# A change to a kernel

A Trainium2 kernel in Tile. Each change is traced through the code before it is run; then its result is given, and at the end why.

## The inputs

From the reference program:

~~~python
D_MODEL = 2048
BATCH = 1
SEQ = 256
DEPTH = 2
HEAD_DIM = 64
SGU_WIDTH = D_MODEL // 2
N_SGU_HEADS = SGU_WIDTH // HEAD_DIM
SGU_HEAD_DIM = SGU_WIDTH // N_SGU_HEADS
CHUNK = 128
ATTN_WIDTH = D_MODEL - SGU_WIDTH
N_Q_HEADS = ATTN_WIDTH // HEAD_DIM
N_KV_HEADS = 4
GROUP = N_Q_HEADS // N_KV_HEADS
WINDOW = 128
BLOCK = 128
NUM_BUCKETS = 32
MAX_DISTANCE = 128
IN_WIDTH = 2 * SGU_WIDTH + N_Q_HEADS * HEAD_DIM + 2 * N_KV_HEADS * HEAD_DIM
D_FF = -(-8 * D_MODEL // (3 * 256)) * 256
EPS = 1e-6
NEG_INF = -1e30
kernel_name = "hybrid_sgu_swa_sink_trunk"
_drawn_inputs = setup_inputs
def setup_inputs(seed: int = 0) -> dict:
    key = jax.random.key(seed)
    ks = jax.random.split(key, 20)
    f32 = jnp.float32
    nrm = lambda k, shape, sc: jax.random.normal(k, shape, f32) * sc
    gain = lambda k, shape: 1.0 + 0.02 * jax.random.normal(k, shape, f32)
    return {
        "x": jax.random.normal(ks[0], (BATCH, SEQ, D_MODEL), f32),
        "rel_bias": nrm(ks[1], (NUM_BUCKETS, N_Q_HEADS), 0.1),
        "norm1_g": gain(ks[2], (DEPTH, D_MODEL)),
        "w_in": nrm(ks[3], (DEPTH, D_MODEL, IN_WIDTH), D_MODEL ** -0.5),
        "sgu_norm_g": gain(ks[4], (DEPTH, N_SGU_HEADS, SGU_HEAD_DIM)),
        "sgu_w": nrm(ks[5], (DEPTH, N_SGU_HEADS, CHUNK, CHUNK), CHUNK ** -0.5),
        "sgu_b": gain(ks[6], (DEPTH, N_SGU_HEADS, CHUNK)),
        "q_norm_g": gain(ks[7], (DEPTH, HEAD_DIM)),
        "k_norm_g": gain(ks[8], (DEPTH, HEAD_DIM)),
        "sinks": nrm(ks[9], (DEPTH, N_Q_HEADS), 0.5),
        "out_norm_a": gain(ks[10], (DEPTH, SGU_WIDTH)),
        "out_norm_b": gain(ks[11], (DEPTH, ATTN_WIDTH)),
        "w_out": nrm(ks[12], (DEPTH, D_MODEL, D_MODEL), D_MODEL ** -0.5),
        "norm2_g": gain(ks[13], (DEPTH, D_MODEL)),
        "w_gate": nrm(ks[14], (DEPTH, D_MODEL, D_FF), D_MODEL ** -0.5),
        "w_up": nrm(ks[15], (DEPTH, D_MODEL, D_FF), D_MODEL ** -0.5),
        "w_down": nrm(ks[16], (DEPTH, D_FF, D_MODEL), D_FF ** -0.5),
    }
def setup_inputs(seed=0):
    import zlib
    import numpy as np
    out = dict(_drawn_inputs(seed))
    spreads = {}
    factors = {'sgu_norm_g': 7.437,
     'sgu_b': 4.959,
     'q_norm_g': 4.72,
     'k_norm_g': 4.646,
     'out_norm_a': 3.962,
     'out_norm_b': 3.755,
     'norm2_g': 3.852,
     'sinks': 5.55}
    for name, (base, spread) in spreads.items():
        noise = np.random.default_rng([zlib.crc32(name.encode()), seed]).standard_normal(out[name].shape)
        drawn = base * np.exp(spread * noise) if base else spread * noise
        out[name] = __import__('jax').numpy.asarray(drawn.astype(out[name].dtype))
    for name, factor in factors.items():
        out[name] = (out[name] * factor).astype(out[name].dtype)
    return out
~~~

## The kernel

This version passes the check below.

~~~python
import itertools
import math
from contextlib import ExitStack
import numpy as np
import concourse.bass as bass
import concourse.tile as tile
from concourse import mybir
from concourse.masks import make_identity
from concourse._compat import with_exitstack
F32 = mybir.dt.float32
F32R = mybir.dt.float32r
BF16 = mybir.dt.bfloat16
AF = mybir.ActivationFunctionType
ALU = mybir.AluOpType
AX = mybir.AxisListType
PSUM = bass.MemoryType.PSUM
P = 128
D = 2048
SEQ = 256
NTOK = SEQ // P
L = 2
HD = 64
NH = 16
NKV = 4
GRP = NH // NKV
WIN = 128
NBUCKET = 32
MAXDIST = 128
SW = 1024
DFF = 5632
NB = 512
KT = D // P
EPS = 1e-6
NEG = -1e30
NI = 3584 // NB
NFF = DFF // NB
ND = D // NB
S_BLOCKS = (1, 2, 3, 4, 5, 6, 7, 8, 9, 10)
GU_BLOCKS = tuple(b for b in range(NFF) if b not in S_BLOCKS)
CHUNK = (2, 3)
ACT_TILES = 8
HALVES = 30 * len(S_BLOCKS)
STD_UNITS = 8 * NFF + 16 * len(GU_BLOCKS)
TAIL = 16
WARM = 12
UNIT_AT = (7, 10, 13, 16, 20, 24)
KV_NORM = (13, 0)
Q_STEPS = 30
Q_FROM = 6
Q_UNITS = (18, 24)
Q1_AT = 6
SPATIAL_AT = ((5, 8), (6, 9))
U_AT = (((3, 6), (2, 3)), ((2, 6), (2, 3)))
END_AT = (((22, 26), (30, 32)), ((26, 28), (30, 32)))
C_G1 = 0
C_G2 = C_G1 + KT
C_GA = C_G2 + KT
C_GB = C_GA + KT // 2
C_SB = C_GB + KT // 2
C_SK = C_SB + NH
C_QG = C_SK + NH
C_KG = C_QG + 1
C_L = C_KG + 1
@with_exitstack
def trunk(ctx, tc, x, xt, w_in, w_q, w_out, w_gate, w_up, w_down, sgu_w, sgu_g, consts,
          band, out):
    nc = tc.nc
    cp = ctx.enter_context(tc.tile_pool(name="cp", bufs=1))
    wp = ctx.enter_context(tc.tile_pool(name="wp", bufs=1))
    tp = ctx.enter_context(tc.tile_pool(name="tp", bufs=8))
    zp = ctx.enter_context(tc.tile_pool(name="zp", bufs=8))
    ap = ctx.enter_context(tc.tile_pool(name="ap", bufs=2))
    sp = ctx.enter_context(tc.tile_pool(name="sp", bufs=4))
    pa = ctx.enter_context(tc.tile_pool(name="pa", bufs=5, space=PSUM))
    pd = ctx.enter_context(tc.tile_pool(name="pd", bufs=2, space=PSUM))
    pm = ctx.enter_context(tc.tile_pool(name="pm", bufs=1, space=PSUM))
    def f(t):
        return t.bitcast(F32)
    def raw_load(src, parts=1):
        raw = wp.tile([P, 2, NB], F32, tag="raw", name="raw", bufs=7)
        n = 2 // parts
        for i in range(parts):
            nc.sync.dma_start(raw[:, i * n : (i + 1) * n, :], src[:, i * n : (i + 1) * n, :])
        return raw
    def split2(raw):
        wh = wp.tile([P, 2, NB], F32R, tag="wh", name="wh", bufs=5)
        wl = wp.tile([P, 2, NB], F32R, tag="wl", name="wl", bufs=4)
        step = 2 if clock[0] > 1 else 1
        for j in range(0, 2, step):
            src = raw[:, j : j + step, :]
            nc.scalar.copy(wh[:, j : j + step, :], src)
            nc.vector.tensor_tensor(
                wl[:, j : j + step, :], src, f(wh[:, j : j + step, :]), ALU.subtract
            )
        return wh, wl
    clock = [0]
    serial = itertools.count()
    pending = []
    def later(delay, fn):
        pending.append((clock[0] + delay, next(serial), fn))
    def tick(w=1.0):
        clock[0] += w
        due = sorted((e for e in pending if e[0] <= clock[0]), key=lambda e: e[:2])
        pending[:] = [e for e in pending if e[0] > clock[0]]
        for e in due:
            e[2]()
    def new_acc(pool=pa, tag="acc"):
        return [pool.tile([P, NB], F32, tag=tag, name=f"{tag}{t}") for t in range(NTOK)]
    turns = itertools.count()
    solo = [False]
    def small_ps(shape, name):
        if solo[0]:
            return pm.tile(shape, F32, tag="sm", name=name)
        pool, tag = ((pm, "sm"), (pd, "dacc"), (pd, "dacc"), (pa, "acc"))[next(turns) % 4]
        return pool.tile(shape, F32, tag=tag, name=name)
    def mm3(acc, ah, al, wh, wl, first, last, again=False):
        nc.tensor.matmul(acc, ah, wh, start=first, stop=False, skip_group_check=again)
        nc.tensor.matmul(acc, ah, wl, start=False, stop=False, skip_group_check=again)
        nc.tensor.matmul(acc, al, wh, start=False, stop=last, skip_group_check=again)
    def unit(src, acts, acc, first, last, again=False):
        raw = raw_load(src, 2 if clock[0] < 4 else 1)
        wh, wl = split2(raw)
        for j in range(2):
            act, aj = acts[j]
            for t in range(NTOK):
                ts = slice(t * P, (t + 1) * P)
                mm3(
                    acc[t], act[:, 0, aj, ts], act[:, 1, aj, ts], wh[:, j, :], wl[:, j, :],
                    first and j == 0, last and j == 1, again,
                )
        tick()
    def product(srcs, pairs):
        acc = new_acc(pd, "dacc") if solo[0] else new_acc()
        n = len(srcs)
        for i, src in enumerate(srcs):
            unit(src, [(pairs[i], 0), (pairs[i], 1)], acc, i == 0, i == n - 1)
            yield
        return acc
    def run(steps, each=lambda: None):
        while True:
            try:
                next(steps)
            except StopIteration as e:
                return e.value
            each()
    cst = cp.tile([P, L, C_L], F32, tag="cst", name="cst")
    nc.sync.dma_start(cst, consts)
    junk = zp.tile([P, NB], BF16, tag="z", name="junk")
    nc.vector.memset(junk, 1.0)
    heat = small_ps([P, NB], "heat")
    for i in range(WARM):
        nc.tensor.matmul(heat, junk[:, :P], junk, start=i == 0, stop=i == WARM - 1)
    mhalf = cp.tile([P, 16], F32, tag="mhalf", name="mhalf")
    nc.vector.memset(mhalf, -0.5)
    tab = cp.tile([P, 16], F32, tag="tab", name="tab")
    nc.scalar.copy(tab, mhalf)
    ident = cp.tile([P, P], F32, tag="ident", name="ident")
    make_identity(nc, ident)
    def small(shape, name):
        return sp.tile(shape, F32, tag=name, name=name)
    anchor = [None]
    def inv_rms(ss, n, width):
        ms = small([P, n], f"ms{n}")
        nc.vector.tensor_scalar(ms, ss, 1.0 / width, EPS, ALU.mult, ALU.add)
        r = small([P, n], f"ir{n}")
        anchor[0] = nc.gpsimd.tensor_tensor(r, ms, mhalf[:, :n], ALU.pow)
        return r
    def split_gain(ps, lay, col, tag):
        pair = tp.tile([P, 2, 2, SEQ], F32R, tag=tag, name=tag)
        for j in range(2):
            g = cst[:, lay, col + j : col + j + 1]
            nc.scalar.activation(pair[:, 0, j, :], ps[:, j, :], AF.Copy, scale=g)
            nc.vector.scalar_tensor_tensor(
                pair[:, 1, j, :], ps[:, j, :], g, f(pair[:, 0, j, :]), ALU.mult, ALU.subtract
            )
        return pair
    def transpose_pair(blocks, ps=None):
        ps = small_ps([P, 2, SEQ], "ps_t") if ps is None else ps
        for j in range(2):
            for t in range(NTOK):
                nc.tensor.transpose(
                    ps[:, j, t * P : (t + 1) * P], blocks[t][:, j * P : (j + 1) * P], ident
                )
        return ps
    def sum_sq(dst, src):
        void = zp.tile([P, NB], BF16, tag="z", name="void")
        nc.scalar.activation(void[:, : src.free_size()], src, AF.Square, accum_out=dst)
    def finish_rms(ss, width):
        tot = small([P, NTOK], "tot")
        nc.vector.tensor_reduce(tot, ss, AX.X, ALU.add)
        r = inv_rms(tot, NTOK, width)
        return [r[:, t : t + 1] for t in range(NTOK)]
    def head_inv(zs, n, then):
        sqs = []
        for z in zs:
            sq = zp.tile([P, NB], F32, tag="z", name="sq")
            nc.scalar.activation(sq[:, : n * HD], z, AF.Square)
            sqs.append(sq)
        def power():
            ss = small([P, NTOK * n], f"hs{n}")
            for t, sq in enumerate(sqs):
                nc.vector.tensor_reduce(
                    ss[:, t * n : (t + 1) * n],
                    sq[:, : n * HD].rearrange("p (h d) -> p h d", d=HD), AX.X, ALU.add,
                )
            r = inv_rms(ss, NTOK * n, HD)
            later(1.5, lambda: then([r[:, t * n : (t + 1) * n] for t in range(NTOK)]))
        later(1, power)
    def bc(a, n):
        return a.unsqueeze(2).to_broadcast([P, a.shape[1], n])
    xres = cp.tile([P, NTOK, D], F32, tag="xres", name="xres")
    pairs1 = []
    ss1 = small([P, NTOK, ND], "ss4")
    def gained(ps, lay, col):
        g = zp.tile([P, 2, SEQ], F32, tag="z", name="g")
        for j in range(2):
            nc.scalar.activation(
                g[:, j, :], ps[:, j, :], AF.Copy, scale=cst[:, lay, col + j : col + j + 1]
            )
        return g
    def extend(g, pool, tag):
        q = g.rearrange("p j (t c) -> p (j t) c", t=NTOK)
        e = zp.tile([P, 4, P], F32, tag="z", name="e")
        nc.vector.tensor_tensor(
            e[:, 0:2, :], q[:, 0::3, :], q[:, 1:2, :].to_broadcast([P, 2, P]), ALU.subtract
        )
        nc.vector.scalar_tensor_tensor(
            e[:, 2, :], e[:, 0, :], -1.0, q[:, 3, :], ALU.mult, ALU.subtract
        )
        nc.vector.scalar_tensor_tensor(
            e[:, 3, :], e[:, 2, :], -1.0, q[:, 2, :], ALU.mult, ALU.subtract
        )
        x = pool.tile([P, 2, 4, P], F32R, tag=tag, name="ext", bufs=8)
        nc.scalar.copy(x[:, 0], e)
        nc.vector.tensor_tensor(x[:, 1], e, f(x[:, 0]), ALU.subtract)
        return x
    def combine(ps, lay, col, ext):
        g = gained(ps, lay, col)
        pair = tp.tile([P, 2, 2, SEQ], F32R, tag="hT", name="hT")
        nc.scalar.copy(pair[:, 0], g)
        nc.vector.tensor_tensor(pair[:, 1], g, f(pair[:, 0]), ALU.subtract)
        ext.append(extend(g, ap, "big"))
        return pair
    def seven(src, pairs, ext, out, end=lambda sg: None):
        bank = [pa.tile([P, NB], F32, tag="acc", name=f"m{i}") for i in range(5)]
        def s_unit(raw, m, i, op, first, last):
            wh, wl = split2(raw)
            for j in range(2):
                ah, al = (op(2 * i + j, h) for h in range(2))
                mm3(
                    bank[m], ah, al, wh[:, j, :], wl[:, j, :], first and j == 0,
                    last and j == 1, m in (0, 2),
                )
            tick(0.5)
        def a_op(k, t):
            return lambda p, h: pairs[p][:, h, k, t * P : (t + 1) * P]
        def e_op(n):
            return lambda p, h: ext[p][:, h, n, :]
        kept = []
        for i in range(4):
            b11 = raw_load(src(0, 0, i))
            b12 = raw_load(src(0, 1, i))
            b22 = raw_load(src(1, 1, i))
            t2 = ap.tile([P, 2, NB], F32, tag="spt", name="t2", bufs=4)
            first, last = i == 0, i == 3
            s_unit(b11, 0, i, a_op(0, 0), first, last)
            yield
            nc.vector.tensor_tensor(b11, b11, b12, ALU.add)
            nc.vector.tensor_tensor(t2, b11, b22, ALU.add)
            s_unit(b11, 1, i, e_op(1), first, last)
            yield
            nc.vector.tensor_tensor(b12, b12, b22, ALU.add)
            s_unit(t2, 3, i, e_op(2), first, last)
            nc.gpsimd.dma_start(t2, src(1, 0, i), accum_op=ALU.add)
            yield
            s_unit(b22, 4, i, e_op(3), first, last)
            yield
            s_unit(b12, 2, i, e_op(0), first, last)
            yield
            kept.append(t2)
        m0, c12, c21, c22 = (
            zp.tile([P, NB], F32, tag="z", name=v) for v in ("m0", "c12", "c21", "c22")
        )
        nc.scalar.copy(m0, bank[0])
        nc.vector.tensor_tensor(m0, bank[3], m0, ALU.add)
        yield
        def add(out, x, y):
            nc.vector.tensor_tensor(out, x, y, ALU.add)
        steps = {
            0: lambda: add(c21, bank[2], m0),
            1: lambda: (nc.scalar.copy(bank[2], c21), add(c12, bank[1], m0)),
            2: lambda: (add(c22, bank[1], c21), add(c12, bank[4], c12)),
            5: lambda: out(0, bank[0], m0, c12),
        }
        for i in range(8):
            if i < 4:
                s_unit(raw_load(src(1, 0, i)), 0, i, a_op(1, 0), False, i == 3)
            else:
                s_unit(kept[i - 4], 2, i - 4, a_op(1, 1), False, i == 7)
            yield
            steps.get(i, lambda: None)()
        later(1, lambda: out(1, bank[2], c21, c22))
        end([m0, c21])
        yield
    def q_product(lay, pairs, ext):
        q = {"k": 0}
        q["steps"] = seven(
            lambda r, c, i: w_q[lay, c, i, r], pairs, ext, lambda *a: q["out"](*a)
        )
        return q
    def q_to(q, share):
        while q["k"] < min(share, 1) * Q_STEPS:
            solo[0] = True
            next(q["steps"])
            q["k"] += 1
            solo[0] = q["k"] < Q_STEPS
    ext1 = []
    def first_pair(p, pairs=pairs1, ext=ext1):
        xr = zp.tile([P, 2, SEQ], F32, tag="z", name="xr")
        nc.sync.dma_start(xr, xt[:, 2 * p : 2 * p + 2, :])
        pairs.append(split_gain(xr, 0, C_G1 + 2 * p, "hT"))
        later(1.5, lambda: ext.append(extend(gained(xr, 0, C_G1 + 2 * p), tp, "aT")))
    def load_x(t, h, ss=ss1):
        c = slice(h * D // 2, (h + 1) * D // 2)
        nc.sync.dma_start(xres[:, t, c], x[t * P : (t + 1) * P, c])
        for n in range(2 * h, 2 * h + 2):
            sum_sq(ss[:, t, n : n + 1], xres[:, t, n * NB : (n + 1) * NB])
    for p in range(2):
        first_pair(p)
    for p in range(2, KT // 2):
        later(p - 1, lambda p=p: first_pair(p))
    for i in range(2 * NTOK):
        later(8 + 3 * i, lambda i=i: load_x(i // 2, i % 2))
    now_q = q_product(0, pairs1, ext1)
    for lay in range(L):
        layer = {}
        def begin(lay=lay, layer=layer, ss1=ss1):
            layer["rstd1"] = finish_rms(ss1, D)
            nsink = small([P, NH], "nsink")
            nc.vector.tensor_scalar(nsink, cst[:, lay, C_SK : C_SK + NH], -1.0, None, ALU.mult)
            layer["nsink"] = nsink
            nr = small([P, NTOK], "nr")
            layer["nrstd1"] = [nr[:, t : t + 1] for t in range(NTOK)]
            for t in range(NTOK):
                nc.vector.tensor_scalar(
                    layer["nrstd1"][t], layer["rstd1"][t], -1.0, None, ALU.mult
                )
        zkv = []
        kT = zp.tile([P, 2, SEQ], F32, tag="z", name="kT")
        def kv_norm(acc, lay=lay, layer=layer, zkv=zkv, kT=kT):
            kd = []
            zz = ap.tile([P, NTOK, NB], F32, tag="big", name="zkv", bufs=8)
            for t in range(NTOK):
                zkv.append(zz[:, t])
                if lay > 0:
                    nc.scalar.activation(zz[:, t], acc[t], AF.Copy, scale=layer["rstd1"][t])
                else:
                    nc.scalar.copy(zz[:, t], acc[t])
            def scaled(inv):
                for t in range(NTOK):
                    k = zp.tile([P, NKV, HD], F32, tag="z", name="k")
                    kin = zkv[t][:, : NKV * HD].rearrange("p (h d) -> p h d", d=HD)
                    nc.vector.tensor_tensor(k, kin, bc(inv[t], HD), ALU.mult)
                    kd.append(k.rearrange("p h d -> p (h d)"))
            def to_T():
                ps = transpose_pair(kd)
                nc.scalar.activation(kT, ps, AF.Copy, scale=cst[:, lay, C_KG : C_KG + 1])
            def norm():
                if lay == 0:
                    for t in range(NTOK):
                        nc.scalar.mul(zkv[t], zkv[t], layer["rstd1"][t])
                head_inv([z[:, : NKV * HD] for z in zkv], NKV, scaled)
                later(5, to_T)
            later(KV_NORM[lay], norm)
        qT = [
            ap.tile([P, 4, SEQ], F32, tag="big", name=f"qT{b}", bufs=8) for b in range(2)
        ]
        qz = ([], [])
        def q_out(t, psum, z, c, layer=layer, qz=qz):
            nc.scalar.activation(z, psum, AF.Copy, scale=layer["rstd1"][t])
            qz[0].append(z)
            qz[1].append(c)
        def q_norm(b, lay=lay, layer=layer, qT=qT, qz=qz):
            qn = qz[b]
            if b == 1:
                for t in range(NTOK):
                    nc.scalar.mul(qn[t], qn[t], layer["nrstd1"][t])
            def scaled(inv):
                for t in range(NTOK):
                    z3 = qn[t].rearrange("p (h d) -> p h d", d=HD)
                    nc.vector.tensor_tensor(z3, z3, bc(inv[t], HD), ALU.mult)
            head_inv(qn, 8, scaled)
            def to_T(c):
                ps = transpose_pair([qn[t][:, 2 * c * P : (2 * c + 2) * P] for t in range(NTOK)])
                nc.scalar.activation(
                    qT[b][:, 2 * c : 2 * c + 2, :], ps, AF.Copy,
                    scale=cst[:, lay, C_QG : C_QG + 1],
                )
            for c in range(2):
                later(3 + 2 * c, lambda c=c: to_T(c))
        ssb = small([P, NTOK, 2], "ssb")
        ob = {}
        bias = {}
        pairs_b = [None] * NKV
        def load_bias(g, bias=bias):
            bt = ap.tile([P, GRP, SEQ], F32, tag="big", name="bias", bufs=8)
            nc.gpsimd.dma_start(bt, band[g])
            bias[g] = bt
        def attend(gp, t, i0, n, zkv=zkv, kT=kT, qT=qT, ob=ob, bias=bias, layer=layer):
            nk = (t + 1) * P
            nh = 2 * n
            isl = slice(i0, i0 + n)
            nsink = layer["nsink"].rearrange("p (g i) -> p g i", i=GRP)[:, 2 * gp : 2 * gp + 2, isl]
            s = ap.tile([P, 2, n, nk], F32, tag="spt", name="s", bufs=4)
            ps = [small_ps([P, n, nk], f"ps_s{r}") for r in range(2)]
            for i in range(n):
                for r in range(2):
                    rows = slice(HD * r, HD * r + HD)
                    nc.tensor.matmul(
                        ps[r][:, i, :], qT[gp][rows, i0 + i, t * P : (t + 1) * P], kT[rows, gp, :nk],
                        start=True, stop=True,
                    )
            for r in range(2):
                nc.vector.scalar_tensor_tensor(
                    s[:, r], ps[r], 1.0 / math.sqrt(HD), bias[2 * gp + r][:, isl, SEQ - nk :],
                    ALU.mult, ALU.add,
                )
            def row(name):
                return small([P, 2 * GRP], name)[:, :nh].rearrange("p (r i) -> p r i", r=2)
            m, nm, es, den, rden = (row(v) for v in ("m", "nm", "es", "den", "rden"))
            nc.vector.tensor_reduce(m, s, AX.X, ALU.max)
            nc.vector.scalar_tensor_tensor(nm, m, -1.0, nsink, ALU.mult, ALU.min)
            nc.vector.tensor_tensor(es, nm, nsink, ALU.subtract)
            def exps():
                for r in range(2):
                    for i in range(n):
                        nc.scalar.activation(
                            s[:, r, i], s[:, r, i], AF.Exp, bias=nm[:, r, i : i + 1],
                            accum_out=den[:, r, i : i + 1],
                        )
                nc.scalar.activation(es, es, AF.Exp)
            s8 = s.rearrange("p r i (b k) -> p (r i b) k", k=P)
            pts = []
            def turn():
                pt = ap.tile([P, 8, P], F32, tag="spt", name="pt", bufs=4)
                pts.append(pt)
                for half in range(2):
                    pst = small_ps([P, 4, P], "ps_p")
                    for i in range(4):
                        nc.tensor.transpose(pst[:, i, :], s8[:, 4 * half + i, :], ident)
                    nc.scalar.copy(pt[:, 4 * half : 4 * half + 4], pst)
            def weigh():
                pt = pts[0]
                nc.vector.tensor_tensor(rden, den, es, ALU.add)
                nc.vector.reciprocal(rden, rden)
                pv = small_ps([P, 2, n, HD], "ps_v")
                for r in range(2):
                    cols = slice((NKV + 2 * gp + r) * HD, (NKV + 2 * gp + r + 1) * HD)
                    for i in range(n):
                        for b in range(t + 1):
                            nc.tensor.matmul(
                                pv[:, r, i], pt[:, (r * n + i) * (t + 1) + b, :], zkv[b][:, cols],
                                start=b == 0, stop=b == t,
                            )
                if (gp, t) not in ob:
                    ob[gp, t] = zp.tile([P, NB], F32, tag="z", name="ob")
                o4 = ob[gp, t].rearrange("p (r i d) -> p r i d", r=2, d=HD)[:, :, isl]
                nc.vector.tensor_tensor(
                    o4, pv, rden.unsqueeze(3).to_broadcast([P, 2, n, HD]), ALU.mult
                )
            later(1, exps)
            later(2.95, turn)
            later(5, weigh)
        def attend_end(gp, r, lay=lay, ob=ob, ssb=ssb, pairs_b=pairs_b):
            if r == 0:
                for t in range(NTOK):
                    sum_sq(ssb[:, t, gp : gp + 1], ob[gp, t])
            g = 2 * gp + r
            ps = transpose_pair([ob[gp, t][:, r * 2 * P : (r + 1) * 2 * P] for t in range(NTOK)])
            pairs_b[g] = split_gain(ps, lay, C_GB + 2 * g, "aT")
        gate = {}
        def v_gate(b, acc, lay=lay, layer=layer, gate=gate):
            wm = ap.tile([P, 8, P], F32, tag="big", name="wm", bufs=8)
            with tc.issue_after(layer["anchor"].ins):
                nc.gpsimd.dma_start(wm, sgu_w[lay, :, 8 * b : 8 * b + 8, :])
            nc.gpsimd.affine_select(
                out=wm, in_=wm, pattern=[[0, 8], [1, P]], compare_op=ALU.is_ge, fill=0.0,
                base=0, channel_multiplier=-1,
            )
            gb = zp.tile([P, NB], F32, tag="z", name="gb")
            nc.gpsimd.dma_start(gb, sgu_g[lay, b * NB : (b + 1) * NB].partition_broadcast(P))
            v = ap.tile([P, NTOK, NB], F32, tag="big", name="v", bufs=8)
            vh = v.rearrange("p c (h d) -> p h c d", d=HD)
            gate[b] = v
            def spatial(half):
                hs = slice(4 * half, 4 * half + 4)
                ps = small_ps([P, 4, NTOK, HD], "ps_g")
                for h in range(4):
                    nc.tensor.matmul(
                        ps[:, h], wm[:, 4 * half + h, :], vh[:, 4 * half + h],
                        start=True, stop=True,
                    )
                sb = cst[:, lay, C_SB + 8 * b + 4 * half : C_SB + 8 * b + 4 * half + 4]
                for t in range(NTOK):
                    nc.vector.tensor_tensor(vh[:, hs, t], ps[:, :, t], bc(sb, HD), ALU.add)
            for t in range(NTOK):
                nc.scalar.activation(v[:, t], acc[t], AF.Gelu, scale=layer["rstd1"][t])
            def scaled(inv):
                for t in range(NTOK):
                    v3 = v[:, t].rearrange("p (h d) -> p h d", d=HD)
                    nc.vector.tensor_tensor(v3, v3, bc(inv[t], HD), ALU.mult)
                    nc.vector.tensor_tensor(v[:, t], v[:, t], gb, ALU.mult)
            head_inv([v[:, t] for t in range(NTOK)], 8, scaled)
            for half in range(2):
                later(SPATIAL_AT[lay][half], lambda half=half: spatial(half))
        ssa = small([P, NTOK, 2], "ssa")
        pairs_a = []
        def u_gated(b, acc, lay=lay, layer=layer, gate=gate, ssa=ssa, pairs_a=pairs_a):
            us = []
            for t in range(NTOK):
                u = zp.tile([P, NB], F32, tag="z", name="u")
                nc.scalar.activation(u, acc[t], AF.Gelu, scale=layer["rstd1"][t])
                us.append(u)
            def gated():
                for t, u in enumerate(us):
                    nc.vector.tensor_tensor(u, u, gate[b][:, t], ALU.mult)
            def squares():
                for t, u in enumerate(us):
                    sum_sq(ssa[:, t, b : b + 1], u)
            later(1, gated)
            later(2, squares)
            def to_T(c):
                ps = transpose_pair([us[t][:, 2 * c * P : (2 * c + 2) * P] for t in range(NTOK)])
                pairs_a.append(split_gain(ps, lay, C_GA + 4 * b + 2 * c, "aT"))
            for c in range(2):
                later(U_AT[lay][b][c], lambda c=c: to_T(c))
        def norm_block(n, ss, pairs, lay, col, ext=None):
            def to_T(c):
                lo = n * NB + 2 * c * P
                ps = pm.tile([P, 2, SEQ], F32, tag="sm", name="ps_n")
                transpose_pair([xres[:, t, lo : lo + 2 * P] for t in range(NTOK)], ps)
                at = col + 4 * n + 2 * c
                pairs.append(
                    split_gain(ps, lay, at, "hT") if ext is None else combine(ps, lay, at, ext)
                )
            for c in range(2):
                later(2 + c, lambda c=c: to_T(c))
            for t in range(NTOK):
                sum_sq(ss[:, t, n : n + 1], xres[:, t, n * NB : (n + 1) * NB])
        def block(nb, lay=lay, pairs=pairs1):
            return product([w_in[lay, nb, c] for c in range(KT // 2)], pairs)
        now_q["out"] = q_out
        count = [ND * 2 if lay > 0 else -Q_FROM]
        def with_q(q=now_q, count=count, lay=lay):
            count[0] += 1
            if count[0] > 0:
                q_to(q, count[0] / Q_UNITS[lay])
        later(1 if lay > 0 else 21, begin)
        kv_norm(run(block(4), with_q))
        acc = run(block(2), with_q)
        layer["anchor"] = anchor[0]
        v_gate(0, acc)
        if lay == 0:
            v_gate(1, run(block(3), with_q))
        later(1, lambda q_norm=q_norm: q_norm(0))
        later(Q1_AT, lambda q_norm=q_norm: q_norm(1))
        for g in range(2):
            load_bias(g)
        units = [(gp, t, i0, n) for gp in range(2) for t, i0, n in ((0, 0, GRP), (1, 0, 2), (1, 2, 2))]
        for i, (gp, t, i0, n) in enumerate(units):
            at = UNIT_AT[i]
            later(at, lambda gp=gp, t=t, i0=i0, n=n, attend=attend: attend(gp, t, i0, n))
            if i == 2:
                for g in range(2, NKV):
                    later(at, lambda g=g, load_bias=load_bias: load_bias(g))
        for gp in range(2):
            for r in range(2):
                later(END_AT[lay][gp][r], lambda gp=gp, r=r, attend_end=attend_end: attend_end(gp, r))
        rstds = {}
        def finish_mixed(kind, ss, rstds=rstds):
            rstds[kind] = finish_rms(ss, SW)
        later(END_AT[lay][1][0] + 1, lambda ssb=ssb, finish_mixed=finish_mixed: finish_mixed("b", ssb))
        if lay > 0:
            v_gate(1, run(block(3)))
        for b in range(2):
            u_gated(b, run(block(b)))
        later(3, lambda ssa=ssa, finish_mixed=finish_mixed: finish_mixed("a", ssa))
        ss2 = small([P, NTOK, ND], "ss4")
        pairs2 = []
        ext2 = []
        def part(kind, n, rstds=rstds):
            pairs, base = (pairs_b, NKV) if kind == "b" else (pairs_a, 0)
            acc = new_acc()
            for c in range(NKV):
                unit(w_out[lay, n, base + c], [(pairs[c], 0), (pairs[c], 1)], acc, c == 0, c == NKV - 1)
                yield
            for t in range(NTOK):
                xs = xres[:, t, n * NB : (n + 1) * NB]
                nc.vector.scalar_tensor_tensor(
                    xs, acc[t], rstds[kind][t], xs, ALU.mult, ALU.add
                )
        early = [part("a", n) for n in range(2)]
        for p in early:
            next(p)
            next(p)
        for p in early:
            run(p)
        for n in range(2, ND):
            run(part("a", n))
        for n in range(ND):
            run(part("b", n))
            norm_block(n, ss2, pairs2, lay, C_G2, ext2)
        rstd2 = finish_rms(ss2, D)
        nr = small([P, NTOK], "nr")
        nrstd2 = [nr[:, t : t + 1] for t in range(NTOK)]
        def negate(rstd2=rstd2, nrstd2=nrstd2):
            for t in range(NTOK):
                nc.vector.tensor_scalar(nrstd2[t], rstd2[t], -1.0, None, ALU.mult)
        later(2, negate)
        ss1 = small([P, NTOK, ND], "ss4")
        pairs1 = []
        ext1 = []
        final_out = lay == L - 1
        pairs_f = {}
        def act_T(b, c, sg, pairs_f=pairs_f):
            ps = pm.tile([P, 2, SEQ], F32, tag="sm", name="ps_f")
            transpose_pair([sg[t][:, 2 * c * P : (2 * c + 2) * P] for t in range(NTOK)], ps)
            pair = tp.tile([P, 2, 2, SEQ], F32R, tag="aT", name="aT")
            nc.scalar.copy(pair[:, 0], ps)
            nc.vector.tensor_tensor(pair[:, 1], ps, f(pair[:, 0]), ALU.subtract)
            pairs_f.setdefault(b, []).append(pair)
        held = []
        live = [0]
        def release(live=live, held=held, act_T=act_T):
            while held and live[0] < ACT_TILES:
                live[0] += 1
                act_T(*held.pop(0))
        def act_later(b, sg, held=held, release=release):
            for c in range(2):
                def ready(c=c):
                    held.append((b, c, sg))
                    release()
                later(2 + c, ready)
        def gated(t, psum, sg, c, rstd2=rstd2, nrstd2=nrstd2):
            nc.scalar.activation(sg, psum, AF.Silu, scale=rstd2[t])
            nc.vector.scalar_tensor_tensor(sg, c, nrstd2[t], sg, ALU.mult, ALU.mult)
        def s_block(b, lay=lay, pairs2=pairs2, ext2=ext2, gated=gated, act_later=act_later):
            return seven(
                lambda r, c, i: (w_gate, w_up)[c][lay, b, i, r], pairs2, ext2, gated,
                lambda sg: act_later(b, sg),
            )
        seven_done = [False]
        def s_stream(s_block=s_block):
            for b in S_BLOCKS:
                yield from s_block(b)
        seeds = []
        left = [NFF]
        def even(b, w, lay=lay, pairs2=pairs2):
            acc = new_acc(pd, "dacc")
            for i in range(4):
                for q in range(2):
                    acts = [(pairs2[2 * i + j], q) for j in range(2)]
                    unit(w[lay, b, i, q], acts, acc, i == 0 and q == 0, i == 3 and q == 1)
                    yield True
            return acc
        def gate_up(b, even=even, act_later=act_later, seeds=seeds, left=left):
            acc = yield from even(b, w_gate)
            sg = []
            for t in range(NTOK):
                s = zp.tile([P, NB], F32, tag="z", name="sg")
                nc.scalar.activation(s, acc[t], AF.Silu, scale=rstd2[t])
                sg.append(s)
            acc = yield from even(b, w_up)
            for t in range(NTOK):
                nc.vector.scalar_tensor_tensor(
                    sg[t], acc[t], rstd2[t], sg[t], ALU.mult, ALU.mult
                )
                later(1.5 + 0.5 * t, lambda t=t: left[0] < NFF or seeds[0](0, t))
            act_later(b, sg)
        accs = {}
        full = {}
        def seed(n, t, accs=accs, final_out=final_out, seven_done=seven_done):
            if (n, t) not in accs:
                on_pa = seven_done[0] and (final_out or n == 1)
                pool, tag = (pa, "acc") if on_pa else (pd, "dacc")
                accs[n, t] = pool.tile([P, NB], F32, tag=tag, name=f"{tag}{t}")
                nc.scalar.copy(accs[n, t], xres[:, t, n * NB : (n + 1) * NB])
        seeds.append(seed)
        def flush(t, full=full):
            if t in full:
                full.pop(t)()
        def turn_over(t, token, nxt, full=full, flush=flush, seed=seed):
            if full.get(t) is token:
                flush(t)
                if nxt is not None:
                    seed(nxt, t)
        def down(blocks, lay=lay, pairs_f=pairs_f, norm_block=norm_block, ss1=ss1, pairs1=pairs1, ext1=ext1, left=left, live=live, release=release, accs=accs, full=full, seed=seed, flush=flush, turn_over=turn_over):
            left[0] -= len(blocks)
            final = left[0] == 0
            last = final and lay == L - 1
            def out_of(n, t, acc):
                parts = 2 if last and n == ND - 1 else 1
                w = NB // parts
                for i in range(parts):
                    cs = slice(n * NB + i * w, n * NB + (i + 1) * w)
                    xs = xres[:, t, cs]
                    nc.scalar.copy(xs, acc[:, i * w : (i + 1) * w])
                    if last:
                        nc.sync.dma_start(out[t * P : (t + 1) * P, cs], xs)
                if t == NTOK - 1 and final and lay < L - 1:
                    norm_block(n, ss1, pairs1, lay + 1, C_G1, ext1)
            for n in range(ND):
                for t in range(NTOK):
                    if seven_done[0] and (last or n == 1):
                        seed(n, t)
                        flush(t)
                    else:
                        flush(t)
                        seed(n, t)
                if seven_done[0] and n < (ND - 1 if last else 2):
                    for t in range(NTOK):
                        seed(n + 1, t)
                acc = [accs.pop((n, t)) for t in range(NTOK)]
                for k, b in enumerate(blocks):
                    for c in range(2):
                        pair = pairs_f[b][c]
                        unit(
                            w_down[lay, b, n, c], [(pair, 0), (pair, 1)], acc,
                            False, k == len(blocks) - 1 and c == 1, True,
                        )
                        if n == ND - 1:
                            live[0] -= 1
                            release()
                        yield True
                end = final and n == ND - 1
                for t in range(NTOK):
                    token = lambda n=n, t=t, acc=acc: out_of(n, t, acc[t])
                    full[t] = token
                    if end:
                        flush(t)
                    else:
                        nxt = (n + 1) % ND
                        later(1 + 0.5 * t, lambda t=t, token=token, nxt=nxt: turn_over(t, token, nxt))
        def std_stream(gate_up=gate_up, down=down, pairs_f=pairs_f, left=left):
            gus = list(GU_BLOCKS)
            downed = set()
            while left[0]:
                full = [b for b in sorted(pairs_f) if len(pairs_f[b]) == 2 and b not in downed]
                rest = left[0] == len(full)
                if len(full) >= (CHUNK[0] if downed else 1) or rest:
                    blocks = full[: CHUNK[1]]
                    downed.update(blocks)
                    yield from down(blocks)
                elif gus:
                    yield from gate_up(gus.pop(0))
                else:
                    yield False
        other = std_stream()
        done = 0
        for k, _ in enumerate(s_stream()):
            while done * HALVES < (k + 1) * (STD_UNITS - TAIL) and next(other, False):
                done += 1
        seven_done[0] = True
        if lay < L - 1:
            now_q = q_product(lay + 1, pairs1, ext1)
        done = -2 * ND
        for went in other:
            if not went:
                tick()
                continue
            done += 1
            if lay < L - 1 and done > 0:
                q_to(now_q, done / Q_UNITS[1])
def _bucket(dist):
    n = np.maximum(dist, 0)
    exact = NBUCKET // 2
    nf = np.maximum(n, 1).astype(np.float32)
    large = exact + (
        np.log(nf / np.float32(exact)) / np.float32(math.log(MAXDIST / exact))
        * np.float32(NBUCKET - exact)
    ).astype(np.int32)
    return np.where(n < exact, n, np.minimum(large, NBUCKET - 1))
def _blocks(w):
    l, k, n = w.shape
    return np.ascontiguousarray(
        w.reshape(l, k // (2 * P), 2, P, n // NB, NB).transpose(0, 4, 1, 3, 2, 5)
    )
def _parities(w):
    l, k, n = w.shape
    return w.reshape(l, k // (4 * P), 2, 2, P, n // NB, NB).transpose(0, 5, 1, 3, 4, 2, 6)
def _cols(g):
    return g.reshape(-1, P).T
def kernel(**inputs):
    import concourse.bacc as bacc
    from concourse.bass_utils import run_bass_kernel_spmd
    a = {k: np.asarray(v) for k, v in inputs.items()}
    x = a["x"].reshape(SEQ, D)
    xt = x.T.reshape(KT, P, SEQ).transpose(1, 0, 2)
    consts = np.concatenate(
        [
            np.concatenate(
                [
                    _cols(a["norm1_g"][l]),
                    _cols(a["norm2_g"][l]),
                    _cols(a["out_norm_a"][l]),
                    _cols(a["out_norm_b"][l]),
                    a["sgu_b"][l].T,
                    np.broadcast_to(a["sinks"][l], (P, NH)),
                    np.concatenate([a["q_norm_g"][l]] * 2)[:, None],
                    np.concatenate([a["k_norm_g"][l]] * 2)[:, None],
                ],
                axis=1,
            )[:, None]
            for l in range(L)
        ],
        axis=1,
    )
    dist = np.arange(P)[:, None] + P - np.arange(SEQ)[None]
    valid = (dist >= 0) & (dist < WIN)
    band = np.where(valid[..., None], a["rel_bias"][_bucket(dist)], np.float32(NEG))
    band = band.transpose(2, 0, 1).reshape(NKV, GRP, P, SEQ).transpose(0, 2, 1, 3)
    q0, q1 = 2 * SW, 2 * SW + NH * HD
    wq = a["w_in"][:, :, q0:q1].reshape(L, D, 2, 2, GRP, HD).transpose(0, 1, 2, 4, 3, 5)
    w_in = np.concatenate([a["w_in"][:, :, :q0], a["w_in"][:, :, q1:]], axis=2)
    down = a["w_down"].reshape(L, NFF, 2, 2, P, ND, NB).transpose(0, 1, 5, 2, 4, 3, 6)
    arrays = {
        "x": x,
        "xt": xt,
        "w_in": _blocks(w_in),
        "w_q": _parities(wq.reshape(L, D, NH * HD)),
        "w_out": _blocks(a["w_out"]),
        "w_gate": _parities(a["w_gate"]),
        "w_up": _parities(a["w_up"]),
        "w_down": down,
        "sgu_w": a["sgu_w"].transpose(0, 3, 1, 2),
        "sgu_g": a["sgu_norm_g"].reshape(L, SW),
        "consts": consts,
        "band": band,
    }
    arrays = {f"in_{k}_dram": np.ascontiguousarray(v) for k, v in arrays.items()}
    nc = bacc.Bacc("TRN2", target_bir_lowering=False, num_devices=1, dynamic_dma_scratch_size=4096)
    args = [
        nc.dram_tensor(k, v.shape, mybir.dt.from_np(v.dtype), kind="ExternalInput").ap()
        for k, v in arrays.items()
    ]
    args.append(nc.dram_tensor("out_0_dram", (SEQ, D), F32, kind="ExternalOutput").ap())
    with tile.TileContext(nc) as tc:
        trunk(tc, *args)
    r = run_bass_kernel_spmd(nc, [arrays], core_ids=[0])
    return r.results[0]["out_0_dram"].reshape(1, SEQ, D)
~~~

## The check

Each version is built for the chip and then run in the instruction-level simulator with its race detector on. The run must end, and the outputs must be finite and agree with the reference within bounds. A version can fail by a data race, a semaphore race, a deadlock, NaN or inf, wrong values, a read of memory that it has not written, or a refusal by the build. The simulator fills memory that was never written with NaN and refuses most reads of bytes that still belong to an earlier tile. Tile gives a tile its slot at its first write; tiles of one tag take their slots in the order in which the code first writes them, while other ready work may be reordered; a deadlock over slots is found when the kernel is built. The race detector takes semaphore waits and drains, with what follows from them, as order. Queue order serves between TensorE's matmuls and transposes, except in the row-tile case below; on another engine it does not order a compute instruction's write after an earlier compute instruction's read, whatever the distance. It also counts as data races, when nothing orders them, two engines on one PSUM bank and 32-partition quadrant, reads included; two matmuls from different row tiles of one tiling mode into one bank and quadrant; and two Pool instructions in which different Q7 cores both read or both write the same 16 partitions, the cores being counted from each operand's start partition. A wait on an engine's compute instruction covers its earlier compute instructions. Most reads of SBUF or PSUM bytes last written under another tensor's name are refused, padding included.

## Change 1, to the kernel above

~~~diff
--- before.py
+++ after.py
@@ -43,15 +43,19 @@
 STD_UNITS = 8 * NFF + 16 * len(GU_BLOCKS)
 TAIL = 16
 WARM = 12
-UNIT_AT = (7, 10, 13, 16, 20, 24)
+UNIT_AT = (8, 11, 14, 17, 21, 25)
 KV_NORM = (13, 0)
 Q_STEPS = 30
-Q_FROM = 6
-Q_UNITS = (18, 24)
+Q_FROM = 8
+Q_UNITS = (16, 24)
 Q1_AT = 6
-SPATIAL_AT = ((5, 8), (6, 9))
-U_AT = (((3, 6), (2, 3)), ((2, 6), (2, 3)))
-END_AT = (((22, 26), (30, 32)), ((26, 28), (30, 32)))
+Q_T = (((4, 6), (6, 9)), ((4, 6), (4, 7)))
+SPATIAL_AT = (((5, 8), (6, 9)), ((6, 9), (7, 10)))
+U_AT = (((2, 5), (2, 3)), ((3, 7), (2, 3)))
+END_AT = (((23, 27), (31, 33)), ((22, 27), (31, 33)))
+FF_FIRST = 3
+EXT_AT = 5
+GATE_LOAD = ((14, 23), (5, 15))
 C_G1 = 0
 C_G2 = C_G1 + KT
 C_GA = C_G2 + KT
@@ -315,11 +319,17 @@
             q["k"] += 1
             solo[0] = q["k"] < Q_STEPS
     ext1 = []
+    xrs = [None]
     def first_pair(p, pairs=pairs1, ext=ext1):
-        xr = zp.tile([P, 2, SEQ], F32, tag="z", name="xr")
-        nc.sync.dma_start(xr, xt[:, 2 * p : 2 * p + 2, :])
+        if p % 2 == 0:
+            xrs[0] = ap.tile([P, 4, SEQ], F32, tag="big", name="xr", bufs=8)
+            if p > 0:
+                nc.sync.dma_start(xrs[0], xt[:, 2 * p : 2 * p + 4, :])
+        xr = xrs[0][:, 2 * (p % 2) : 2 * (p % 2) + 2, :]
+        if p < 2:
+            nc.sync.dma_start(xr, xt[:, 2 * p : 2 * p + 2, :])
         pairs.append(split_gain(xr, 0, C_G1 + 2 * p, "hT"))
-        later(1.5, lambda: ext.append(extend(gained(xr, 0, C_G1 + 2 * p), tp, "aT")))
+        later(EXT_AT + 0.5 * p, lambda: ext.append(extend(gained(xr, 0, C_G1 + 2 * p), tp, "aT")))
     def load_x(t, h, ss=ss1):
         c = slice(h * D // 2, (h + 1) * D // 2)
         nc.sync.dma_start(xres[:, t, c], x[t * P : (t + 1) * P, c])
@@ -397,7 +407,7 @@
                     scale=cst[:, lay, C_QG : C_QG + 1],
                 )
             for c in range(2):
-                later(3 + 2 * c, lambda c=c: to_T(c))
+                later(Q_T[lay][b][c], lambda c=c: to_T(c))
         ssb = small([P, NTOK, 2], "ssb")
         ob = {}
         bias = {}
@@ -479,16 +489,19 @@
             ps = transpose_pair([ob[gp, t][:, r * 2 * P : (r + 1) * 2 * P] for t in range(NTOK)])
             pairs_b[g] = split_gain(ps, lay, C_GB + 2 * g, "aT")
         gate = {}
-        def v_gate(b, acc, lay=lay, layer=layer, gate=gate):
+        def gate_load(b, lay=lay, layer=layer, gate=gate):
             wm = ap.tile([P, 8, P], F32, tag="big", name="wm", bufs=8)
-            with tc.issue_after(layer["anchor"].ins):
+            with tc.issue_after(anchor[0].ins):
                 nc.gpsimd.dma_start(wm, sgu_w[lay, :, 8 * b : 8 * b + 8, :])
             nc.gpsimd.affine_select(
                 out=wm, in_=wm, pattern=[[0, 8], [1, P]], compare_op=ALU.is_ge, fill=0.0,
                 base=0, channel_multiplier=-1,
             )
+            gate[b] = wm
+        def v_gate(b, acc, lay=lay, layer=layer, gate=gate):
+            wm = gate[b]
             gb = zp.tile([P, NB], F32, tag="z", name="gb")
-            nc.gpsimd.dma_start(gb, sgu_g[lay, b * NB : (b + 1) * NB].partition_broadcast(P))
+            nc.scalar.dma_start(gb, sgu_g[lay, b * NB : (b + 1) * NB].partition_broadcast(P))
             v = ap.tile([P, NTOK, NB], F32, tag="big", name="v", bufs=8)
             vh = v.rearrange("p c (h d) -> p h c d", d=HD)
             gate[b] = v
@@ -512,7 +525,7 @@
                     nc.vector.tensor_tensor(v[:, t], v[:, t], gb, ALU.mult)
             head_inv([v[:, t] for t in range(NTOK)], 8, scaled)
             for half in range(2):
-                later(SPATIAL_AT[lay][half], lambda half=half: spatial(half))
+                later(SPATIAL_AT[lay][b][half], lambda half=half: spatial(half))
         ssa = small([P, NTOK, 2], "ssa")
         pairs_a = []
         def u_gated(b, acc, lay=lay, layer=layer, gate=gate, ssa=ssa, pairs_a=pairs_a):
@@ -557,9 +570,9 @@
                 q_to(q, count[0] / Q_UNITS[lay])
         later(1 if lay > 0 else 21, begin)
         kv_norm(run(block(4), with_q))
-        acc = run(block(2), with_q)
-        layer["anchor"] = anchor[0]
-        v_gate(0, acc)
+        later(GATE_LOAD[lay][0], lambda gate_load=gate_load: gate_load(0))
+        later(GATE_LOAD[lay][1], lambda gate_load=gate_load: gate_load(1))
+        v_gate(0, run(block(2), with_q))
         if lay == 0:
             v_gate(1, run(block(3), with_q))
         later(1, lambda q_norm=q_norm: q_norm(0))
@@ -757,8 +770,10 @@
                     yield False
         other = std_stream()
         done = 0
+        while done < FF_FIRST and next(other):
+            done += 1
         for k, _ in enumerate(s_stream()):
-            while done * HALVES < (k + 1) * (STD_UNITS - TAIL) and next(other, False):
+            while done < FF_FIRST + (k + 1) * (STD_UNITS - TAIL - FF_FIRST) / HALVES and next(other, False):
                 done += 1
         seven_done[0] = True
         if lay < L - 1:
~~~

### Trace

1. The diff, hunk by hunk.
 - Constants: `UNIT_AT`, `U_AT` and `END_AT` shift. `Q_FROM` goes 6 to 8 and `Q_UNITS[0]` 18 to 16. `Q_T`, `FF_FIRST`, `EXT_AT` and `GATE_LOAD` are new. `SPATIAL_AT` gains an index b.
 - `first_pair`: `xr` leaves tag "z" for [P, 4, SEQ] tiles in tag "big" (8 slots). The `extend` call moves to `EXT_AT + 0.5 * p`.
 - `q_norm`: the transposes are timed by `Q_T`.
 - `gate_load` is split from `v_gate`, `gate[b]` first holds `wm`, and `gb` is loaded from the scalar queue.
 - `spatial` timing takes the new index.
 - Main flow: two `later` calls for `gate_load`; `layer["anchor"]` is removed.
 - Feed-forward: `FF_FIRST` standard units run before the seven-product stream.

2. Pairs and extensions in layer 0. `first_pair(2)` runs at clock 1 and loads `xt[:, 4:8]`; p=3 takes the second half of that tile. p=6 loads 12:16, which is in bounds. p=0 and p=1 each load their own half. The extensions come due at 5, 5.5, 7, 8.5, 10, 11.5, 13 and 14.5, so the list order holds. Is `ext[0]`, `ext[1]` ready for the first q step that uses it? The count starts at -8, so the first q step comes at clock 9. The timing closes.

3. Gate loads in layer 0. Block 4 ends at clock 8, so the loads are due at 22 and 31. Block 2 contributes 8 units and 15 q steps of 0.5, ending at 23.5. Block 3 contributes 8 units and 13 ticking q steps, ending at 38. Both loads therefore precede `v_gate(0)` at 23.5 and `v_gate(1)` at 38. `begin` at 21 has set `anchor[0]` through `inv_rms`. No KeyError and no None there.

4. Layer 1 gate loads. With T the end of block 4, the loads come at T+5 and T+15. `v_gate(0)` comes at T+12 (8 units and 8 ticking steps) and `v_gate(1)` at T+20. This closes too.

5. Where do the accumulators go after the `Q_FROM` change? `product` chooses at its first `next`: `acc = new_acc(pd, "dacc") if solo[0] else new_acc()`. `solo[0]` becomes True only inside `q_to`, which `with_q` calls only `if count[0] > 0`.
 - Before: the count starts at -6. Units 7 and 8 of block 4 give counts 1 and 2, so `solo[0]` is True when block 2 begins, and block 2 uses the two `pd` banks.
 - After: the count starts at -8 and is 0 after block 4's eighth unit. `solo[0]` is still False when block 2 begins, so block 2 takes two "acc" tiles of `pa`, which has `bufs=5`.

6. What shares `pa` with block 2? After its first unit, count is 1 and `q_to(q, 1/16)` runs steps while k < 1.875, so two steps. That starts `seven`, which makes `bank = [pa.tile(...) for i in range(5)]`. Block 4's two accumulators are read by `kv_norm` at clock 8 and free. The "acc" first writes in code order are block 2's t=0 and t=1, then bank[0] (step 1), bank[1] (step 2), bank[3] (step 3), bank[4] (step 4) and bank[2] (step 5). The five slots are filled at bank[3]. Each tile is one 2 KiB bank, and `pa`, `pd` and `pm` hold 5+2+1 = 8 banks, so there is no spare one.

7. Who frees a slot for bank[4]? Either block 2's accumulators or banks 0, 1 and 3.
 - Block 2's are last read by `nc.scalar.activation(v[:, t], acc[t], AF.Gelu, ...)` in `v_gate(0)`, after all eight units of block 2.
 - Banks 0, 1 and 3 are read only after step 20.
 - So bank[4] and bank[2] have to wait for units of block 2 that come later in the code.

8. Can reordering save it? The matmuls of block 2 do not depend on bank[4], so they could move ahead. They do need weight tiles from `split2`: "wh" with `bufs=5` and "wl" with `bufs=4`, whose first writes keep code order. q steps per block 2 unit are bounded by 30c/16:
 - unit 1, steps 1-2
 - unit 2, steps 3-4
 - unit 3, steps 5-6
 - unit 4, steps 7-8
 - unit 5, steps 9-10
 - unit 6.

9. Held "wl" tiles. Step 4 (bank[4]) holds one, since its matmuls cannot start and `wl` is released only after them. Step 5 (bank[2]) holds a second. Steps 6, 7 and 8 use banks 0, 1 and 3, which have slots, so their tiles come back. Step 9 (bank[4], i=1) holds a third and step 10 (bank[2], i=1) a fourth. All four "wl" slots are now held by matmuls that wait for a PSUM slot.
 Unit 6 of block 2 calls `split2` and needs a fifth "wl". It waits for step 4's matmuls, those wait for block 2's accumulator to be released, and that waits for units 6, 7 and 8. The cycle is closed on any order of ready work, because the "acc" and "wl" first writes keep code order.

10. Was the same cycle in the earlier kernel? There block 4's pair was in `pa`, and count 2, after its last unit, ran steps 3 and 4. Bank[4] then waited only for `kv_norm`'s copies of an accumulator whose matmuls were all already issued. Block 2 sat in `pd`, so at most one or two `wl` tiles were held. The new count of exactly 0 at the block boundary is the difference.

11. Tag "big" in layer 0. At clock 52, live are `zkv`, `v1`, two biases and two `qT`, and the two new biases make 8 of 8. `wm1` and `v0` ended at clock 47. The query transposes at 43, 45, 50 and 53 precede attends at 46 and 55. This closes.

12. Mixed output in layer 0, from clock 38. The last `weigh` is at 38+25+5 = 68. `attend_end` falls at 61, 65, 69 and 71, and part "b" reads `pairs_b[3]` at 73. `pairs_a` arrives at 48, 51, 56 and 57, against first reads of entries 0 and 1 from 54. No missing entry.

13. Feed-forward start. Three `gate_up` units read `pairs2[0..3]`, already made by earlier norm blocks, and their accumulators sit in `pd` while `seven` takes `pa`. `gb` on the scalar queue is a plain load without cast, which the Trainium skill's DMA page allows from ACT. Nothing fails here.

14. Weighing. The only fault found is the slot cycle of steps 5 to 9. It comes in layer 0's second projection block and does not depend on timing. `pa` would need seven "acc" tiles with five slots, and the four "wl" slots fill with blocked work before block 2 can finish. The forecast is that the build reports a deadlock over slots.

Verdict before the run: it deadlocks (chance of passing: 4 in 100).

### Result

The version deadlocked.

~~~text
DeadlockException: Deadlock detected!
Tile m4_390 (needed by I-479, InstMatmult from kernel.py::121) is waiting for a slot of tag 'acc' of pool 'pa' (bufs=5); all of that tag's slots are held by acc0_356, acc1_357, m0_386, m1_387, m3_389.
Tile wh_665 (needed by I-667, InstTensorCopy from kernel.py::95) is waiting for a slot of tag 'wh' (without tag= or offset=, a tile's tag is its name) of pool 'wp' (bufs=5); all of that tag's slots are held by wh_475, wh_513, wh_620, wh_630, wh_642.
Tile wl_643 (needed by I-645, InstTensorTensor from kernel.py::96) is waiting for a slot of tag 'wl' (without tag= or offset=, a tile's tag is its name) of pool 'wp' (bufs=4); all of that tag's slots are held by wl_476, wl_514, wl_621, wl_631.
Tile raw_822 (needed by I-823, InstDMACopy from kernel.py::87) is waiting for a slot of tag 'raw' (without tag= or offset=, a tile's tag is its name) of pool 'wp' (bufs=7); all of that tag's slots are held by raw_640, raw_658, raw_660, raw_662, raw_687, raw_754, raw_797.
If the tiles on a line above must be live at the same time, raise bufs= for their tag or give some of them another tag.
  line 862, in kernel: with tile.TileContext(nc) as tc:
~~~

## Trying a fix

Steps 5 to 9 already found this. m4_390 is bank[4]; the 'acc' slots are held by acc0_356 and acc1_357, block 2's pair, and by m0_386, m1_387, m3_389. wl_475's partner wl_476, with wl_514, wl_621, wl_631, fills the four "wl" slots. `Q_FROM = 8` leaves `solo[0]` False at the block boundary.

~~~diff
--- before.py
+++ after.py
@@ -567,4 +567,6 @@
         def with_q(q=now_q, count=count, lay=lay):
             count[0] += 1
+            if count[0] == 0:
+                solo[0] = True
             if count[0] > 0:
                 q_to(q, count[0] / Q_UNITS[lay])
~~~

At count 0, after block 4's last unit, `solo[0]` turns True, so block 2 takes the two `pd` banks. bank[4] and bank[2] then wait only for `kv_norm`'s copies of block 4's pair. No clock or q step moves, and layer 1, starting at 16 - hence above 0, is untouched. Until the first q step `small_ps` could only be sent to `pm`. What remains is a second fault hidden by the deadlock: tag "z" reaches 8 of 8 near clock 38. Chance of passing: 79 in 100.

The patched version passed the check.

The pass confirms that the changed schedule runs once block 2's pair leaves `pa`; it was not run on a chip. The patch cures the fault and gives up nothing of the change. The placement now rests on the count having reached 0 by that boundary, so a `Q_FROM` above 8 would put block 2's pair back in `pa`. Two slips: "wl_475's partner wl_476" should name wh_475, and layer 1 is not "starting at 16": `ND * 2` is 8. The "second fault" that the try saw in tag "z" was only a risk: eight of eight slots in use makes a later tile wait, and the pass shows that the wait ends.

## Why change 1 failed

The rule, from the check's text, is that tiles of one tag are first written in code order, so a tile waiting for a slot holds back the later ones of its tag. "acc" of `pa` has `bufs=5`. With `Q_FROM = 6`, counts 1 and 2 fell inside block 4, so `solo[0]` was already True when block 2 chose its pool, and its pair went to `pd`.

On a chip. The build stops while the instructions are being ordered, so no program exists and nothing reaches a chip.

The trace in hindsight. The forecast was right. Step 5 decided it by evaluating `solo[0]` at block 2's first step, and steps 6 to 9 followed it to the full cycle. The message bears out the five holders of step 6 and the four held "wl" tiles of step 9, with a `wh` granted but its `wl` refused. The recount gives 2, 4, 6, 8 and 10 query steps after units 1 to 5, as step 8 needs. The "one or two `wl` tiles" of step 10 was an estimate. The clock sums of steps 11 and 12 hold for the patched version too, since its patch moves no tick, and its pass shows that none of those shifted times brings a second fault.

To carry over. When a constant shifts where one generator starts beside another, evaluate every pool choice that reads a flag which the building code changes, at the exact moment the choice is made. Then count the tag's slots and the staging tiles held by work that is blocked behind them.
